# A change to a kernel

A Trainium2 kernel in Tile. Each change is traced through the code before it is run; then its result is given, and at the end why.

## The inputs

From the reference program:

~~~python
D_MODEL = 1024
BATCH = 1
SEQ = 256
DEPTH = 2
CHUNK = 64
MIX_WIDTH = D_MODEL
RWKV_HEADS = 8
RWKV_HEAD_DIM = 64
RWKV_WIDTH = RWKV_HEADS * RWKV_HEAD_DIM
DECAY_LORA = 64
ICL_LORA = 64
GATE_LORA = 128
RWKV_IN = 3 * RWKV_WIDTH + DECAY_LORA + ICL_LORA + GATE_LORA
RET_HEADS = 4
RET_QK_DIM = 64
RET_V_DIM = 128
RET_QK_WIDTH = RET_HEADS * RET_QK_DIM
RET_V_WIDTH = RET_HEADS * RET_V_DIM
RET_IN = 2 * RET_QK_WIDTH + 2 * RET_V_WIDTH
PROJ_WIDTH = RWKV_IN + RET_IN
D_FF = 2816
ROPE_BASE = 10000.0
NORM_EPS = 1e-6
LN_X_EPS = 64e-5
kernel_name = "hybrid_rwkv7_retnet_macaron_trunk"
_drawn_inputs = setup_inputs
def setup_inputs(seed: int = 0) -> dict:
    key = jax.random.key(seed)
    ks = jax.random.split(key, 32)
    f32 = jnp.float32
    def nrm(k, shape, scale):
        return jax.random.normal(k, shape, f32) * scale
    decay_speed = -7.0 + 5.0 * jnp.linspace(0.0, 1.0, RWKV_WIDTH, dtype=f32) ** 0.85 + 0.5
    return {
        "x": nrm(ks[0], (BATCH, SEQ, D_MODEL), 1.0),
        "ffn1_norm": 1.0 + nrm(ks[1], (DEPTH, D_MODEL), 0.1),
        "ffn1_w_gate": nrm(ks[2], (DEPTH, D_MODEL, D_FF), D_MODEL ** -0.5),
        "ffn1_w_up": nrm(ks[3], (DEPTH, D_MODEL, D_FF), D_MODEL ** -0.5),
        "ffn1_w_down": nrm(ks[4], (DEPTH, D_FF, D_MODEL), D_FF ** -0.5),
        "mix_norm": 1.0 + nrm(ks[5], (DEPTH, D_MODEL), 0.1),
        "w_in": nrm(ks[6], (DEPTH, D_MODEL, PROJ_WIDTH), D_MODEL ** -0.5),
        "shift_mu": jax.random.uniform(ks[7], (DEPTH, RWKV_IN), f32),
        "w0": decay_speed[None, :] + nrm(ks[8], (DEPTH, RWKV_WIDTH), 0.1),
        "w_lora_up": nrm(ks[9], (DEPTH, DECAY_LORA, RWKV_WIDTH), 0.1),
        "a0": nrm(ks[10], (DEPTH, RWKV_WIDTH), 0.1),
        "a_lora_up": nrm(ks[11], (DEPTH, ICL_LORA, RWKV_WIDTH), 0.5 * ICL_LORA ** -0.5),
        "g_lora_up": nrm(ks[12], (DEPTH, GATE_LORA, RWKV_WIDTH), GATE_LORA ** -0.5),
        "k_k": 0.85 + nrm(ks[13], (DEPTH, RWKV_WIDTH), 0.05),
        "k_a": 1.0 + nrm(ks[14], (DEPTH, RWKV_WIDTH), 0.05),
        "r_k": nrm(ks[15], (DEPTH, RWKV_HEADS, RWKV_HEAD_DIM), 0.1),
        "ln_x_w": 1.0 + nrm(ks[16], (DEPTH, RWKV_WIDTH), 0.1),
        "ln_x_b": nrm(ks[17], (DEPTH, RWKV_WIDTH), 0.01),
        "w_out": nrm(ks[18], (DEPTH, MIX_WIDTH, D_MODEL), MIX_WIDTH ** -0.5),
        "ffn2_norm": 1.0 + nrm(ks[19], (DEPTH, D_MODEL), 0.1),
        "ffn2_w_gate": nrm(ks[20], (DEPTH, D_MODEL, D_FF), D_MODEL ** -0.5),
        "ffn2_w_up": nrm(ks[21], (DEPTH, D_MODEL, D_FF), D_MODEL ** -0.5),
        "ffn2_w_down": nrm(ks[22], (DEPTH, D_FF, D_MODEL), D_FF ** -0.5),
        "final_norm": 1.0 + nrm(ks[23], (D_MODEL,), 0.1),
    }
def setup_inputs(seed=0):
    import zlib
    import numpy as np
    out = dict(_drawn_inputs(seed))
    spreads = {}
    factors = {'k_k': 3.041, 'ln_x_b': 8.0}
    for name, (base, spread) in spreads.items():
        noise = np.random.default_rng([zlib.crc32(name.encode()), seed]).standard_normal(out[name].shape)
        drawn = base * np.exp(spread * noise) if base else spread * noise
        out[name] = __import__('jax').numpy.asarray(drawn.astype(out[name].dtype))
    for name, factor in factors.items():
        out[name] = (out[name] * factor).astype(out[name].dtype)
    return out
~~~

## The kernel

This version passes the check below. Parts that the changes do not touch are left out, as marked.

~~~python
import math
from contextlib import ExitStack
import numpy as np
import concourse.bass as bass
import concourse.tile as tile
from concourse import mybir
from concourse._compat import with_exitstack
F32 = mybir.dt.float32
F32R = mybir.dt.float32r
BF16 = mybir.dt.bfloat16
AF = mybir.ActivationFunctionType
ALU = mybir.AluOpType
AX = mybir.AxisListType
PSUM = bass.MemoryType.PSUM
D = 1024
S = 256
P = 128
NT = S // P
KD = D // P
DFF = 2816
NB = DFF // 256
# ... lines 22 to 35 stand in the diff
RH = 4
# ... lines 37 to 60 stand in the diff
        elif len(shape) == 4:
            v = v.rearrange("p (a b c) -> p a b c", a=shape[1], b=shape[2])
        return v
class Trunk:
    def __init__(self, ctx, tc, x, w, vecs, lora, fgain, consts, out):
        self.tc, self.nc = tc, tc.nc
        self.x_d, self.w_d, self.out_d = x, w, out
        self.vecs_d, self.lora_d = vecs, lora
        cp = ctx.enter_context(tc.tile_pool(name="const", bufs=1))
# ... lines 70 to 90 stand in the diff
        nc.gpsimd.memset(self.scan[:, ::CH], 0.0)
        self.fg_d = fgain
        self.rings, self.nsmall = {}, C_SCAN + 256
        self.nhalf = self.few(8, "nhalf")
        nc.vector.memset(self.nhalf, -0.5)
        self.ident = self.c[:, C_ID:C_ID + P]
# ... lines 97 to 106 stand in the diff
        if name not in self.rings:
            self.rings[name] = [0, self.nsmall]
            self.nsmall += n * bufs
            assert self.nsmall <= NBASE
        ring = self.rings[name]
        c = ring[1] + n * (ring[0] % bufs)
        ring[0] += 1
        return self.c[:, c:c + n]
    def layer_vecs(self, l):
        nc = self.nc
        self.v = self.few(NVEC, "vec", 2)
        nc.scalar.dma_start(self.v, self.vecs_d[l])
        self.hv = self.few(22, "hvec", 2)
        nc.vector.tensor_scalar(self.hv[:, 0:14], self.v[:, V_MU:V_MU + 14], -1.0, 1.0, op0=ALU.mult, op1=ALU.add)
        nc.vector.tensor_scalar(self.hv[:, 14:22], self.v[:, V_W0:V_W0 + 8], 0.5, None, op0=ALU.mult)
        self.layer = l
# ... lines 123 to 140 stand in the diff
        nc.tensor.matmul(ps, lhsT=ah, rhs=wl, start=False, stop=False)
        nc.tensor.matmul(ps, lhsT=al, rhs=wh, start=False, stop=stop)
    def split(self, hi, lo, src):
        nc = self.nc
        nc.scalar.activation(hi, src, AF.Copy)
        nc.vector.tensor_tensor(lo, src, hi.bitcast(F32), op=ALU.subtract)
    def rms(self, t, name):
        nc = self.nc
        junk = self.A.get([P, D], "junk", BF16)
        ss = self.few(1, "ss", 4)
        nc.scalar.activation(junk, self.x[t], AF.Square, accum_out=ss)
        ms = self.few(1, "ms", 4)
        nc.vector.tensor_scalar(ms, ss, 1.0 / D, EPS, op0=ALU.mult, op1=ALU.add)
# ... lines 154 to 163 stand in the diff
                k = 4 * g + j
                nc.tensor.transpose(ps[:, j, :], self.x[t][:, k * P:(k + 1) * P], self.ident)
# ... lines 166 to 172 stand in the diff
        self.norm_T(t, col)
        xh, xl, R = self.xh[t], self.xl[t], self.R[t]
        hts = []
        def to_features(hh):
            tr = self.ptr.tile([P, 2, P], F32, name="tr")
            for j in range(2):
                nc.tensor.transpose(tr[:, j, :], hh[:, j * P:(j + 1) * P], self.ident)
            ht = self.A.get([P, 2, 2, P], "ht", F32R)
            self.split(ht[:, 0], ht[:, 1], tr)
            hts.append(ht)
        hh = None
        for b in range(NB):
            ps = self.pgu.tile([P, 512], F32, name="gu")
            for k in range(KD):
                wh, wl = self.weights(base + 2 * b + k // 4, 512 * (k % 4), 512)
# ... lines 188 to 199 left out
        acc = [(self.ppr, self.pch)[t].tile([P, 512], F32, name=("pre", "ch")[t]) for _ in range(2)]
        for b in range(NB):
# ... lines 202 to 204 left out
            for m, (j, n) in enumerate(order):
                wh, wl = self.weights(base + 2 * NB + b, 1024 * j + 512 * n, 512)
# ... lines 207 to 218 left out
    def proj_block(self, t, base, blk):
        h0 = 0 if blk == 0 else 1 + 2 * (blk - 1)
        width = 256 if blk == 0 else 512
        per = 2048 // width
        ps = self.pgu.tile([P, 512], F32, name="gu")
        for h in range(KD // per):
            for j in range(per):
                k = per * h + j
                wh, wl = self.weights(base + h0 + h, width * j, width)
                self.mm3(ps[:, :width], self.xh[t][:, k, :], self.xl[t][:, k, :], wh, wl, k == 0, k == KD - 1)
                if width * (j + 1) % 1024 == 0 and k < KD - 1:
                    yield None
        yield ps
    def shifted(self, t, ps, nblk, mu, stream):
        nc, A = self.nc, self.A
        tok = A.get([P, nblk * P], "tok")
        nc.scalar.activation(tok, ps[:, :nblk * P], AF.Copy, scale=self.R[t])
        tr = self.ptr.tile([P, nblk, P], F32, name="tr")
        for j in range(nblk):
            nc.tensor.transpose(tr[:, j, :], tok[:, j * P:(j + 1) * P], self.ident)
        if t == 0:
            last = self.few(nblk, f"last{stream}").unsqueeze(2)
# ... lines 241 to 244 left out
        for j in range(nblk):
            nc.scalar.activation(d[:, j, :], tr[:, j, :], AF.Copy, scale=self.hv[:, mu + j:mu + j + 1])
            nc.vector.scalar_tensor_tensor(d[:, j, 1:], tr[:, j, 0:P - 1], self.v[:, V_MU + mu + j:V_MU + mu + j + 1],
                                           d[:, j, 1:], op0=ALU.mult, op1=ALU.add)
        if t == 1:
            nc.vector.tensor_tensor(d[:, :, 0:1], d[:, :, 0:1], self.last[stream], op=ALU.add)
        return d
    def vb(self, off, n=P):
        return bc(self.v[:, off:off + 4], [P, 4, n])
    def half_sigmoid(self, out, ps, col):
        nc = self.nc
# ... lines 256 to 270 stand in the diff
        nc.vector.tensor_scalar(m0[:, 1, :], m0[:, 1, :], 0.5, 0.5, op0=ALU.mult, op1=ALU.add)
        zw = self.ppr.tile(full, F32, name="pre")
        za = self.ppr.tile(full, F32, name="pre")
        zg = self.ppr.tile(full, F32, name="pre")
        lw, lg = self.lora
        for p in range(NPAIR):
            nc.tensor.matmul(zw[:, p, :], lhsT=lw[0:64, p * P:(p + 1) * P], rhs=m0[0:64, 0, :], start=True, stop=True)
        for p in range(NPAIR):
            nc.tensor.matmul(za[:, p, :], lhsT=lw[64:128, p * P:(p + 1) * P], rhs=m0[64:128, 0, :], start=True, stop=True)
        for p in range(NPAIR):
            nc.tensor.matmul(zg[:, p, :], lhsT=lg[:, p * P:(p + 1) * P], rhs=m0[:, 1, :], start=True, stop=True)
        sw = A.get(full, "sw")
        self.half_sigmoid(sw, zw, 14)
        a = A.get(full, "a")
        self.half_sigmoid(a, za, 18)
        g = A.get(full, "g")
        ACT(g, zg, AF.Copy)
# ... lines 288 to 307 stand in the diff
        sq = A.get(full, "sq")
        ACT(sq, kk, AF.Square)
        ssp = self.ptr.tile([P, 8], F32, name="tr")
        for p in range(NPAIR):
            nc.tensor.matmul(ssp[:, 2 * p:2 * p + 2], lhsT=sq[:, p, :], rhs=self.c[:, C_SEL:C_SEL + 2], start=True, stop=True)
        ssm = self.few(8, "ssm", 4)
        nc.vector.tensor_scalar(ssm, ssp, 1e-24, None, op0=ALU.max)
        rs = self.few(8, "rs", 4)
        nc.gpsimd.tensor_tensor(rs, ssm, self.nhalf, op=ALU.pow)
        ACT(sq.rearrange("p a (b c) -> p (a b) c", b=2), bc(rs, [P, 8, HD]), AF.Copy)
        rb = self.ptr.tile(full, F32, name="tr")
        for p in range(NPAIR):
            nc.tensor.transpose(rb[:, p, :], sq[:, p, :], self.ident)
        TT(kk, kk, rb, op=ALU.mult)
        kh = A.get(full, "kh")
        STT(kh, a, -1.0, self.vb(V_KA), op0=ALU.add, op1=ALU.mult)
        STT(kh, kh, 1.0, k, op0=ALU.add, op1=ALU.mult)
        TT(a, kk, a, op=ALU.mult)
        bk, ar = [], []
        ipv = ip.rearrange("p (a j) b -> p a j b", j=2)
        prv = pr.rearrange("p (a j) b -> p a j b", j=2)
        def ck(v, j):
# ... lines 330 to 383 stand in the diff
        bps = self.ptr.tile(full, F32, name="tr")
        for p in range(NPAIR):
# ... lines 386 to 412 stand in the diff
        full = [P, 4, P]
        n = 16
        d1 = self.dp.tile([64, n * n], F32, name="d1")
        d2 = self.dp.tile([64, n * n], F32, name="d2")
        quads = "(a b) (s i) -> (b s) a i"
        nc.sync.dma_start(d1.rearrange(quads, b=8, s=n), dg.rearrange("q j p i -> q (j p) i"))
# ... lines 419 to 428 left out
        for w in (2, 4, 8):
            sh = [64, w, w, w]
            for step in range(2):
                for b in range(0, n, 2 * w):
# ... lines 433 to 435 left out
                    lo, hi = slice(b, b + w), slice(b + w, b + 2 * w)
                    left = m[:, lo, hi] if step == 0 else xi[:, lo, lo]
                    right = xi[:, hi, hi] if step == 0 else y
                    TT(p3, left.unsqueeze(2).to_broadcast(sh),
                       right.rearrange("u k j -> u j k").unsqueeze(1).to_broadcast(sh), op=ALU.mult)
                for b in range(0, n, 2 * w):
                    o = b // (2 * w) * w ** 3
                    p3 = prod[0:64, o:o + w ** 3].rearrange("u (i j k) -> u i j k", i=w, j=w)
                    y = yi[:, o // w:o // w + w * w].rearrange("u (i j) -> u i j", i=w)
                    nc.vector.tensor_reduce(y if step == 0 else xi[:, b:b + w, b + w:b + 2 * w], p3, axis=AX.X, op=ALU.add)
# ... lines 446 to 451 stand in the diff
        half = [P, NPAIR, HD]
        tt = []
# ... lines 454 to 473 stand in the diff
                for b in range(0, P, 2 * w):
                    c = b % 64
                    nc.vector.tensor_copy(ei[b:b + w, :, b + w:b + 2 * w], els[j][b:b + w, :, c + w:c + 2 * w])
                ps = mm4(ei, tn[j])
# ... lines 478 to 545 stand in the diff
        nc.vector.tensor_reduce(vr, ysq, axis=AX.X, op=ALU.add)
# ... lines 547 to 566 stand in the diff
        qk = A.get([P, 8, HD], "qk")
        nc.scalar.activation(qk, ps.rearrange("p (a b) -> p a b", a=8), AF.Copy, scale=self.R[t])
        cos = self.c[:, C_COS + 32 * t:C_COS + 32 * t + 32].unsqueeze(1).to_broadcast([P, 16, 32])
        sin = self.c[:, C_SIN + 32 * t:C_SIN + 32 * t + 32].unsqueeze(1).to_broadcast([P, 8, 32])
        rot = A.get([P, 8, HD], "rot")
        TT(rot.rearrange("p a (h b) -> p (a h) b", h=2), qk.rearrange("p a (h b) -> p (a h) b", h=2), cos, op=ALU.mult)
        tmp = A.get([P, 8, HD], "rtmp")
        TT(tmp[:, :, 0:32], qk[:, :, 32:64], sin, op=ALU.mult)
        TT(tmp[:, :, 32:64], qk[:, :, 0:32], sin, op=ALU.mult)
        TT(rot[:, :, 0:32], rot[:, :, 0:32], tmp[:, :, 0:32], op=ALU.subtract)
        TT(rot[:, :, 32:64], rot[:, :, 32:64], tmp[:, :, 32:64], op=ALU.add)
        tr = self.ptr.tile([P, 4, P], F32, name="tr")
        rf = rot.rearrange("p a b -> p (a b)")
        for j in range(4):
# ... lines 581 to 586 stand in the diff
        nc.vector.tensor_scalar(hr, self.R[t], 0.5, None, op0=ALU.mult)
        th = A.get([P, 512], "th")
        nc.scalar.activation(th, ps, AF.Tanh, scale=hr)
# ... lines 590 to 597 stand in the diff
        rmask = self.c[:, C_RET:C_RET + 2 * RH * P].rearrange("p (d b m i) -> p d b m i", d=2, b=2, m=2)
        for jt in range(t + 1):
            for par in range(2):
                ps = self.ptr.tile([P, 2, P], F32, name="tr")
                q = slice(64 * par, 64 * par + 64)
                for m in range(2):
                    nc.tensor.matmul(ps[:, m, :], lhsT=self.qkT[jt][q, 2 + m, :],
                                     rhs=self.qkT[t][q, m, :], start=True, stop=True)
                s = A.get([P, 2, P], "sc")
                nc.vector.tensor_tensor(s, ps, rmask[:, t - jt, par], op=ALU.mult)
                sc[jt, par] = s
        o_ps = self.ptr.tile(full, F32, name="tr")
        for h in range(RH):
            for jt in range(t + 1):
                nc.tensor.matmul(o_ps[:, h, :], lhsT=sc[jt, h % 2][:, h // 2, :],
                                 rhs=self.rv[jt][:, h * P:(h + 1) * P], start=jt == 0, stop=jt == t)
        sq = A.get(full, "rsq")
        ss = self.few(RH, "rss", 4)
        for h in range(RH):
            nc.scalar.activation(sq[:, h, :], o_ps[:, h, :], AF.Square, accum_out=ss[:, h:h + 1])
        nc.vector.tensor_scalar(ss, ss, 1.0 / P, EPS, op0=ALU.mult, op1=ALU.add)
# ... lines 619 to 625 stand in the diff
            nc.tensor.transpose(tr[:, j, :], sq[:, j, :], self.ident)
        mh = A.get(full, "rh", F32R)
        ml = A.get(full, "rl", F32R)
        self.split(mh, ml, tr)
        self.mixr[t] = (mh, ml)
# ... lines 631 to 637 stand in the diff
                w = A.get([P, RW], "lora")
                nc.scalar.dma_start(w, self.lora_d[self.layer][:, i * RW:(i + 1) * RW])
                self.lora.append(w)
            self.qkT = {}
            self.rkb = A.get([P, 4, P], "rkb")
# ... lines 643 to 682 stand in the diff
        self.rms(t, 0)
        for n in range(2):
            s = slice(512 * n, 512 * n + 512)
            if len(self.fg) <= n:
                fg = self.A.get([P, 512], "fg")
                nc.scalar.dma_start(fg, self.fg_d[:, s].to_broadcast([P, 512]))
                self.fg.append(fg)
# ... lines 690 to 693 left out
    def stream(self, t, stages):
        for n, (kind, l) in enumerate(stages):
            base = l * PIECES
# ... lines 697 to 711 left out
    def run(self, stages, lag=LAG):
        a, b = self.stream(0, stages), self.stream(1, stages)
        for _ in range(lag):
            next(a)
        live = [a, b]
        while live:
            for s in list(live):
                if next(s, StopIteration) is StopIteration:
                    live.remove(s)
@with_exitstack
def hybrid_trunk(ctx, tc, x, w, vecs, lora, fgain, consts, out, stages=STAGES):
    Trunk(ctx, tc, x, w, vecs, lora, fgain, consts, out).run(stages)
def constants():
    f = np.float32
    c = np.zeros((P, NCONST), f)
# ... lines 727 to 740 stand in the diff
        c[:, C_COS + 32 * t:C_COS + 32 * t + 32] = np.cos(ang)
        c[:, C_SIN + 32 * t:C_SIN + 32 * t + 32] = np.sin(ang)
    lg = np.log(1.0 - 2.0 ** (-5.0 - np.arange(RH)))
    ret = np.zeros((P, 2, 2, 2, P), np.float64)
    j, ii = i[:, None], i[None, :]
    for h in range(RH):
        near = np.where(j // CH == ii // CH, np.exp(lg[h] * np.abs(ii - j)), np.where(j < ii, np.exp(lg[h] * (ii - j)), 0.0))
        ret[:, 0, h % 2, h // 2] = near * HD ** -0.5
# ... lines 749 to 756 left out
def gate_up(g, u):
    both = np.stack([g.reshape(2, 4, P, NB, 256), u.reshape(2, 4, P, NB, 256)], axis=4)
# ... lines 759 to 778 left out
        vecs.append(np.concatenate([cols(v) for v in (
            a["ffn1_norm"][l], a["mix_norm"][l], a["ffn2_norm"][l], mu, a["w0"][l], a["a0"][l], a["k_k"][l],
            a["k_a"][l], a["r_k"][l].reshape(-1), a["ln_x_w"][l], a["ln_x_b"][l])], axis=1))
# ... lines 782 to 785 left out
def launch(arrays, stages):
# ... lines 787 to 789 left out
    feeds, args = {}, []
    for name, v in arrays.items():
        v = np.ascontiguousarray(v)
        feeds[f"in_{name}"] = v
        args.append(nc.dram_tensor(f"in_{name}", v.shape, mybir.dt.from_np(v.dtype), kind="ExternalInput").ap())
    args.append(nc.dram_tensor("out", (NT, P, D), F32, kind="ExternalOutput").ap())
# ... lines 796 to 798 left out
~~~

## The check

Each version is built for the chip and then run in the instruction-level simulator with its race detector on. The run must end, and the outputs must be finite and agree with the reference within bounds. A version can fail by a data race, a semaphore race, a deadlock, NaN or inf, wrong values, a read of memory that it has not written, or a refusal by the build. The simulator fills memory that was never written with NaN and refuses most reads of bytes that still belong to an earlier tile. Tile gives a tile its slot at its first write; tiles of one tag take their slots in the order in which the code first writes them, while other ready work may be reordered; a deadlock over slots is found when the kernel is built.

## Change 1, to the kernel above

~~~diff
--- before.py
+++ after.py
@@ -22,14 +22,15 @@
 DEPTH = 2
 RW = 512
 HD = 64
-NRAW = 4
-NHL = 6
+NRAW = 3
+PB = (3, 3, 2, 2)
+NHL = (5, 4, 5, 6)
+FIRST = 2
 LAG = 2
-CHP = 0
-INVP = 0
-WAIT = (3, 5)
+PLAN = ("mkrqegRvJabcW...w", "mkrqegRvJabcW.....w")
 PAUSE = (1, 1)
 NPAIR = 4
+URGENT = {}
 BUFS = 8
 SIZE = {F32: 4, F32R: 4, BF16: 2}
 CH = 64
@@ -37,24 +38,34 @@
 EPS = 1e-6
 LNX_EPS = 64e-5
 KAPPA = math.exp(-0.5)
+PROJ = {"m": (0, "rwkv_decay"), "k": (1, "rwkv_key"), "r": (2, "rwkv_receptance"), "v": (3, "rwkv_value"),
+        "g": (4, "ret_gate"), "q": (5, "ret_qk"), "e": (6, "ret_value")}
 PIECES = 33 + 13 + 4 + 33
 V_F1, V_MIX, V_F2, V_MU, V_W0, V_A0, V_KK, V_KA, V_RK, V_LW, V_LB = 0, 8, 16, 24, 38, 42, 46, 50, 54, 58, 62
 NVEC = 66
-C_ID, C_MASK, C_ONES, C_CEN, C_SEL, C_COS, C_SIN, C_BLK, C_FOLD, C_RET = 0, 128, 256, 384, 512, 514, 578, 642, 714, 778
+C_ID, C_MASK, C_ONES, C_CEN, C_SEL, C_COS, C_SIN, C_BLK, C_RET = 0, 128, 320, 448, 576, 578, 642, 706, 778
 NCONST = C_RET + 2 * RH * P
 C_SCAN = NCONST
 NBASE = 2560
 STAGES = [(k, l) for l in range(DEPTH) for k in ("f1", "mix", "f2")] + [("out", 0)]
 def bc(ap, shape):
     return ap.unsqueeze(2).to_broadcast(shape)
+def urgent(f):
+    def g(self, t, *args):
+        ahead = URGENT.get(f.__name__, (0, 0))[t]
+        if not ahead:
+            return f(self, t, *args)
+        with self.tc.high_priority(offset=ahead):
+            return f(self, t, *args)
+    return g
 class Tiles:
     def __init__(self, pool):
         self.pool, self.n = pool, 0
-    def get(self, shape, name, dt=F32):
+    def get(self, shape, name, dt=F32, bufs=BUFS):
         self.n += 1
         elems = int(np.prod(shape[1:]))
         size = -(-elems // (2048 // SIZE[dt])) * (2048 // SIZE[dt])
-        t = self.pool.tile([P, size], dt, name=f"{name}_{self.n}", tag=name, bufs=BUFS)
+        t = self.pool.tile([P, size], dt, name=f"{name}_{self.n}", tag=name, bufs=bufs)
         v = t[:, :elems]
         if len(shape) == 3:
             v = v.rearrange("p (a b) -> p a b", a=shape[1])
@@ -70,21 +81,24 @@
         self.cp = cp
         self.sp = ctx.enter_context(tc.tile_pool(name="slots"))
         self.A = Tiles(self.sp)
-        self.rawp = ctx.enter_context(tc.tile_pool(name="raw", bufs=NRAW))
-        self.hlp = ctx.enter_context(tc.tile_pool(name="hl", bufs=NHL))
-        self.xtp = ctx.enter_context(tc.tile_pool(name="xt", bufs=1))
         self.dp = ctx.enter_context(tc.tile_pool(name="dram", bufs=2, space=bass.MemoryType.DRAM))
-        self.pgu = ctx.enter_context(tc.tile_pool(name="pgu", bufs=2, space=PSUM))
-        self.ptr = ctx.enter_context(tc.tile_pool(name="ptr", bufs=2, space=PSUM))
-        self.ppr = ctx.enter_context(tc.tile_pool(name="ppr", bufs=2, space=PSUM))
-        self.pch = ctx.enter_context(tc.tile_pool(name="pch", bufs=2, space=PSUM))
+        self.pgu = ctx.enter_context(tc.tile_pool(name="pgu", bufs=PB[0], space=PSUM))
+        self.ptr = ctx.enter_context(tc.tile_pool(name="ptr", bufs=PB[1], space=PSUM))
+        self.ppr = ctx.enter_context(tc.tile_pool(name="ppr", bufs=PB[2], space=PSUM))
+        self.pch = ctx.enter_context(tc.tile_pool(name="pch", bufs=PB[3], space=PSUM))
         nc = self.nc
-        self.x = []
+        base = cp.tile([P, NBASE + (4 + NRAW) * D], F32, name="base")
+        parts = cp.tile([P, NT, 2, KD, P], F32R, name="parts")
+        self.x, self.xh, self.xl = [], [], []
         for t in range(NT):
-            xt = cp.tile([P, D], F32, name=f"x{t}")
+            xt = base[:, NBASE + t * D:NBASE + t * D + D]
             nc.sync.dma_start(xt, x[t])
             self.x.append(xt)
-        self.c = cp.tile([P, NBASE], F32, name="consts")
+            self.xh.append(parts[:, t, 0])
+            self.xl.append(parts[:, t, 1])
+        self.c = base[:, :NBASE]
+        self.raw = base[:, NBASE + 4 * D:].rearrange("p (n i) -> p n i", n=NRAW)
+        self.nraw = 0
         nc.scalar.dma_start(self.c[:, :NCONST], consts)
         self.scan = self.c[:, C_SCAN:C_SCAN + 256].bitcast(BF16)
         nc.gpsimd.memset(self.scan, 1.0)
@@ -97,10 +111,9 @@
         self.npiece = 0
         self.wq = {}
         self.R = [None, None]
-        self.xh = [None, None]
-        self.xl = [None, None]
         self.fg = []
-        self.ei = [[cp.tile([P, NPAIR, P], F32, name=f"ei{i}{j}") for j in range(2)] for i in range(2)]
+        ei = base[:, NBASE + 2 * D:NBASE + 4 * D].rearrange("p (i j a b) -> p i j a b", i=2, j=2, a=NPAIR)
+        self.ei = [[ei[:, i, j] for j in range(2)] for i in range(2)]
         for x in self.ei[0] + self.ei[1]:
             nc.gpsimd.memset(x, 0.0)
     def few(self, n, name, bufs=1):
@@ -123,18 +136,24 @@
     def half(self, i, h):
         if (i, h) not in self.wq:
             nc = self.nc
-            raw = self.rawp.tile([P, 1024], F32, name="raw")
+            raw = self.raw[:, self.nraw % NRAW]
+            self.nraw += 1
             nc.sync.dma_start(raw, self.w_d[i][:, 1024 * h:1024 * h + 1024])
-            hi = self.hlp.tile([P, 1024], F32R, name="whi")
-            lo = self.hlp.tile([P, 1024], F32R, name="wlo")
-            nc.scalar.activation(hi, raw, AF.Copy)
-            nc.vector.tensor_tensor(lo, raw, hi.bitcast(F32), op=ALU.subtract)
-            self.wq[i, h] = (hi, lo)
+            kind = sum(i % PIECES >= b for b in (33, 33 + FIRST, 46, 50)) % 4
+            parts = []
+            for c in range(2):
+                hi = self.A.get([P, 512], f"whi{kind}", F32R, 2 * NHL[kind])
+                lo = self.A.get([P, 512], f"wlo{kind}", F32R, 2 * NHL[kind])
+                src = raw[:, 512 * c:512 * c + 512]
+                nc.scalar.activation(hi, src, AF.Copy)
+                nc.vector.tensor_tensor(lo, src, hi.bitcast(F32), op=ALU.subtract)
+                parts.append((hi, lo))
+            self.wq[i, h] = parts
         return self.wq[i, h]
     def weights(self, i, col, width):
         h, c = divmod(col, 1024)
-        hi, lo = self.half(i, h)
-        return hi[:, c:c + width], lo[:, c:c + width]
+        hi, lo = self.half(i, h)[c // 512]
+        return hi[:, c % 512:c % 512 + width], lo[:, c % 512:c % 512 + width]
     def mm3(self, ps, ah, al, wh, wl, start, stop):
         nc = self.nc
         nc.tensor.matmul(ps, lhsT=ah, rhs=wh, start=start, stop=False)
@@ -154,10 +173,10 @@
         r = self.few(1, f"R{t}", 2)
         nc.gpsimd.tensor_tensor(r, ms, self.nhalf[:, 0:1], op=ALU.pow)
         self.R[t] = r
+    @urgent
     def norm_T(self, t, col):
         nc = self.nc
-        xh = self.xtp.tile([P, KD, P], F32R, name=f"xh{t}")
-        xl = self.xtp.tile([P, KD, P], F32R, name=f"xl{t}")
+        xh, xl = self.xh[t], self.xl[t]
         for g in range(2):
             ps = self.ptr.tile([P, 4, P], F32, name="tr")
             for j in range(4):
@@ -166,7 +185,6 @@
             xg = self.A.get([P, 4, P], "xg")
             nc.vector.tensor_tensor(xg, ps, bc(self.v[:, col + 4 * g:col + 4 * g + 4], [P, 4, P]), op=ALU.mult)
             self.split(xh[:, 4 * g:4 * g + 4, :], xl[:, 4 * g:4 * g + 4, :], xg)
-        self.xh[t], self.xl[t] = xh, xl
         self.rms(t, col)
     def ffn(self, t, col, base, pause=()):
         nc = self.nc
@@ -256,15 +274,12 @@
         for p in range(NPAIR):
             nc.scalar.activation(out[:, p, :], ps[:, p, :], AF.Tanh, scale=0.5, bias=self.hv[:, col + p:col + p + 1])
         nc.vector.tensor_scalar(out, out, 0.5, 0.5, op0=ALU.mult, op1=ALU.add)
-    def pre_rwkv(self, t, base):
-        nc, A = self.nc, self.A
+    @urgent
+    def rwkv_decay(self, t, ps):
+        nc, A, z = self.nc, self.A, self.z[t]
         TT, ACT, STT = nc.vector.tensor_tensor, nc.scalar.activation, nc.vector.scalar_tensor_tensor
         full = [P, 4, P]
         e, o = slice(0, 64), slice(64, 128)
-        gen = self.proj_block(t, base, 0)
-        for ps in gen:
-            if ps is None:
-                yield
         m0 = self.shifted(t, ps, 2, 0, 0)
         ACT(m0[0:64, 0, :], m0[0:64, 0, :], AF.Tanh)
         ACT(m0[:, 1, :], m0[:, 1, :], AF.Tanh, scale=0.5)
@@ -288,20 +303,21 @@
         cs = A.get([P, 512], "cs")
         nc.vector.tensor_tensor_scan(cs, self.scan, sw.rearrange("p a b -> p (a b)"), 0.0,
                                      op0=ALU.mult, op1=ALU.add)
-        pr = A.get([P, 8, CH + 1], "pr")
-        nc.gpsimd.memset(pr[:, :, 0:1], 1.0)
+        pr = A.get([P, 8, CH], "pr")
         csv = cs.rearrange("p (a b) -> p a b", a=8)
-        ACT(pr[:, :, 1:], csv, AF.Exp, scale=-KAPPA)
+        ACT(pr, csv, AF.Exp, scale=-KAPPA)
         ip = A.get([P, 8, CH], "ip")
         ACT(ip, csv, AF.Exp, scale=KAPPA)
-        pc = self.few(16, f"pc{t}")[0:64].rearrange("p (a b) -> p a b", b=2)
-        for h, q in enumerate((e, o)):
-            ACT(pc[:, :, h], pr[q, :, CH], AF.Copy)
-        yield
-        gen = self.proj_block(t, base, 1)
-        for ps in gen:
-            if ps is None:
-                yield
+        pc = self.few(8, f"pc{t}")
+        ACT(pc, pr[:, :, CH - 1], AF.Copy)
+        z.update(a=a, g=g, pr=pr, ip=ip, pc=pc.rearrange("q (a j) -> q a j", j=2))
+    @urgent
+    def rwkv_key(self, t, ps):
+        nc, A, z = self.nc, self.A, self.z[t]
+        TT, ACT, STT = nc.vector.tensor_tensor, nc.scalar.activation, nc.vector.scalar_tensor_tensor
+        full = [P, 4, P]
+        e, o = slice(0, 64), slice(64, 128)
+        a, pr, ip = z["a"], z["pr"], z["ip"]
         k = self.shifted(t, ps, 4, 2, 1)
         kk = A.get(full, "kk")
         TT(kk, k, self.vb(V_KK), op=ALU.mult)
@@ -330,54 +346,60 @@
             return v.rearrange("p a (j b) -> p a j b", j=2)[:, :, j, :]
         for j in range(2):
             bkj = A.get(full, "bk")
-            TT(bkj[:, :, 0:64], ck(a, j), ipv[:, :, j, :], op=ALU.mult)
-            TT(bkj[:, :, 64:128], ck(kh, j), ipv[:, :, j, :], op=ALU.mult)
+            for q, x in ((e, a), (o, kh), (e, kh), (o, a)):
+                c = 64 if x is kh else 0
+                c = 64 - c if q is e else c
+                TT(bkj[q, :, c:c + 64], ck(x, j)[q], ipv[q, :, j, :], op=ALU.mult)
             bk.append(bkj)
             arj = A.get(full, "ar")
-            STT(arj[:, :, 0:64], ck(kk, j), -1.0, prv[:, :, j, 0:CH], op0=ALU.mult, op1=ALU.mult)
+            c = 64 - 64 * j
+            STT(arj[:, :, c + 1:c + 64], ck(kk, j)[:, :, 1:], -1.0, prv[:, :, j, 0:CH - 1], op0=ALU.mult, op1=ALU.mult)
+            ACT(arj[:, :, c:c + 1], ck(kk, j)[:, :, 0:1], AF.Copy, scale=-1.0)
             ar.append(arj)
-        yield
-        gen = self.proj_block(t, base, 2)
-        for ps in gen:
-            if ps is None:
-                yield
+        z.update(kh=kh, bk=bk, ar=ar, prv=prv, ck=ck)
+    @urgent
+    def rwkv_receptance(self, t, ps):
+        nc, A, z = self.nc, self.A, self.z[t]
+        TT, ACT, STT = nc.vector.tensor_tensor, nc.scalar.activation, nc.vector.scalar_tensor_tensor
+        full = [P, 4, P]
+        e, o = slice(0, 64), slice(64, 128)
+        kh, bk, ar, prv, ck = z["kh"], z["bk"], z["ar"], z["prv"], z["ck"]
         r = self.shifted(t, ps, 4, 6, 2)
         for j in range(2):
-            TT(ar[j][:, :, 64:128], ck(r, j), prv[:, :, j, 1:CH + 1], op=ALU.mult)
-        qp, bkt, els, lws = [], [], [], []
+            TT(ar[j][:, :, 64 * j:64 * j + 64], ck(r, j), prv[:, :, j, :], op=ALU.mult)
+        bkt, els, lbs, kls = [], [], [], []
         misc = A.get([P, 512], "misc")
         dg = misc[:, 0:128].rearrange("q (j p i) -> q j p i", j=2, p=NPAIR)
-        el2 = A.get([P, 2, NPAIR, 64], "el")
-        mask = self.c[:, C_MASK:C_MASK + P].unsqueeze(1).to_broadcast(full)
         for j in range(2):
-            lw2 = []
-            el = el2[:, j]
-            qq = A.get(full, "qp")
-            nc.gpsimd.memset(qq[e, :, 64:128], 0.0)
-            nc.gpsimd.memset(qq[o, :, 0:64], 0.0)
+            m = C_MASK + 64 - 64 * j
+            mask = self.c[0:64, m:m + P].unsqueeze(1).to_broadcast([64, NPAIR, P])
+            gps = []
             for h, q in enumerate((e, o)):
                 gp = self.ptr.tile(full, F32, name="tr")
                 for p in range(NPAIR):
                     nc.tensor.matmul(gp[:, p, :], lhsT=bk[j][q, p, :], rhs=ar[j][q, p, :], start=True, stop=True)
-                lw = A.get(full, "lw")
-                TT(lw, gp, mask, op=ALU.mult)
-                ACT(el[q], lw[e, :, 0:64], AF.Copy)
-                ACT(qq[q, :, 64 * h:64 * h + 64], lw[e, :, 64:128], AF.Copy)
-                ACT(lw[e], ar[j][q], AF.Copy)
-                lw2.append(lw)
-            qp.append(qq)
+                gps.append(gp)
+            lb, kl = A.get(full, "lb"), A.get(full, "kl")
+            TT(lb[o], gps[0][o], mask, op=ALU.mult)
+            TT(lb[e], gps[1][e], mask, op=ALU.mult)
+            TT(kl[e], gps[0][e], mask, op=ALU.mult)
+            TT(kl[o], gps[1][o], mask, op=ALU.mult)
+            lbs.append(lb)
+            kls.append(kl)
+            el = lb[:, :, 64 - 64 * j:128 - 64 * j]
             els.append(el)
-            lws.append(lw2)
             ld = A.get([P, NPAIR, 4, 16], "ld")
             TT(ld, el.rearrange("q p (b i) -> q p b i", b=4),
                self.c[:, C_BLK + 8:C_BLK + 72].rearrange("q (b i) -> q b i", b=4).unsqueeze(1).to_broadcast([P, NPAIR, 4, 16]),
                op=ALU.mult)
             nc.vector.tensor_reduce(dg[:, j], ld.rearrange("q p b i -> q p i b"), axis=AX.X, op=ALU.add)
+            bs = A.get(full, "bs")
+            TT(bs, bk[j], bc(z["pc"][:, :, j], full), op=ALU.mult)
             tr = self.ptr.tile(full, F32, name="tr")
             for p in range(NPAIR):
-                nc.tensor.transpose(tr[:, p, :], bk[j][:, p, :], self.ident)
-            bt = A.get([P, NPAIR, 2, HD], "bkt")
-            ACT(bt, tr.rearrange("q p (h d) -> q p h d", h=2), AF.Copy)
+                nc.tensor.transpose(tr[:, p, :], bs[:, p, :], self.ident)
+            bt = A.get([P, NPAIR, P], "bkt")
+            ACT(bt, tr, AF.Copy)
             bkt.append(bt)
         bn = A.get(full, "bn")
         TT(bn, r, kh, op=ALU.mult)
@@ -386,27 +408,31 @@
             nc.tensor.matmul(bps[:, p, :], lhsT=self.rkb[:, p, :], rhs=bn[:, p, :], start=True, stop=True)
         bo = A.get(full, "bo")
         ACT(bo, bps, AF.Copy)
-        if INVP:
-            with self.tc.high_priority(offset=INVP):
-                tts = self.inverse(t, els, dg, misc)
-        else:
-            tts = self.inverse(t, els, dg, misc)
-        yield
-        gen = self.proj_block(t, base, 3)
-        for ps in gen:
-            if ps is None:
-                yield
+        xc = self.inverse(t, els, dg, misc)
+        z.update(lbs=lbs, kls=kls, bkt=bkt, els=els, bo=bo, xc=xc)
+    @urgent
+    def rwkv_value(self, t, ps):
+        nc, A, z = self.nc, self.A, self.z[t]
+        TT, ACT = nc.vector.tensor_tensor, nc.scalar.activation
+        g, bo = z["g"], z["bo"]
+        full = [P, 4, P]
         v = self.shifted(t, ps, 4, 10, 3)
         tr = self.ptr.tile(full, F32, name="tr")
         for p in range(NPAIR):
             nc.tensor.matmul(tr[:, p, :], lhsT=v[:, p, :], rhs=self.c[:, C_CEN:C_CEN + P], start=True, stop=True)
-        vt = A.get([P, NPAIR, 2, HD], "vt")
-        ACT(vt, tr.rearrange("q p (h d) -> q p h d", h=2), AF.Copy)
+        uvs = []
+        for j in range(2):
+            uv = A.get([P, NPAIR, 2, HD], "uv")
+            for h, q in enumerate((slice(0, 64), slice(64, 128))):
+                nc.gpsimd.memset(uv[q, :, 1 - h, :], 0.0)
+                ACT(uv[q, :, h, :], tr[64 * j:64 * j + 64, :, 64 * h:64 * h + 64], AF.Copy)
+            uvs.append(uv)
         TT(v, bo, v, op=ALU.mult)
         TT(v, v, self.vb(V_LB), op=ALU.add)
         TT(v, v, g, op=ALU.mult)
         TT(g, g, self.vb(V_LW), op=ALU.mult)
-        self.pre[t] = (lws, qp, tts, bkt, vt, v, g, pc)
+        z.update(uvs=uvs, v=v)
+    @urgent
     def inverse(self, t, els, dg, misc):
         nc, A = self.nc, self.A
         TT, ACT = nc.vector.tensor_tensor, nc.scalar.activation
@@ -446,6 +472,13 @@
         nc.sync.dma_start(d2, xi.rearrange("u s i -> u (s i)"))
         xc = misc[:, 128:256].rearrange("q (j p i) -> q j p i", j=2, p=NPAIR)
         nc.sync.dma_start(xc.rearrange("q j p i -> q (j p) i"), d2.rearrange(quads, b=8, s=n))
+        return xc
+    @urgent
+    def merge(self, t):
+        nc, A, n = self.nc, self.A, 16
+        els, xc = self.z[t]["els"], self.z[t]["xc"]
+        TT, ACT = nc.vector.tensor_tensor, nc.scalar.activation
+        full = [P, 4, P]
         sel = self.c[:, C_SEL:C_SEL + 2].unsqueeze(1).unsqueeze(3).to_broadcast([P, NPAIR, 2, HD])
         near = self.c[:, C_BLK + 8:C_BLK + 72:16].unsqueeze(1).unsqueeze(3).to_broadcast([P, NPAIR, 4, n])
         every = self.c[:, C_BLK:C_BLK + 8].unsqueeze(1).unsqueeze(3).to_broadcast([P, NPAIR, 8, n])
@@ -454,20 +487,21 @@
         def mm4(lhs, rhs):
             ps = self.ppr.tile(half, F32, name="pre")
             for p in range(NPAIR):
-                nc.tensor.matmul(ps[:, p, :], lhsT=lhs[:, p, :], rhs=rhs if rhs.shape[1] == HD else rhs[:, p, :],
-                                 start=True, stop=True)
+                nc.tensor.matmul(ps[:, p, :], lhsT=lhs[:, p, :], rhs=rhs[:, p, :], start=True, stop=True)
             return ps
+        def turn(out, x):
+            nc.vector.transpose(out.rearrange("q p j -> q (p j)"), x.rearrange("q p j -> q (p j)"))
         tc, tn = [], []
         for j in range(2):
             tt.append(A.get(full, "tt"))
             TT(tt[j].rearrange("q p (b i) -> q p b i", b=8), xc[:, j].unsqueeze(2).to_broadcast([P, NPAIR, 8, n]),
                every, op=ALU.mult)
-            tc.append(A.get(half, "tc"))
+            both = A.get([P, 2, NPAIR, HD], "tc")
+            tc.append(both[:, 0])
+            tn.append(both[:, 1])
             TT(tc[j].rearrange("q p (b i) -> q p b i", b=4), xc[:, j].unsqueeze(2).to_broadcast([P, NPAIR, 4, n]),
                near, op=ALU.mult)
-        for j in range(2):
-            tn.append(A.get(half, "tn"))
-            ACT(tn[j], mm4(tt[j], self.c[:, C_FOLD:C_FOLD + HD]), AF.Copy)
+            turn(tn[j], tc[j])
         for i, w in enumerate((16, 32)):
             for j in range(2):
                 ei = self.ei[i][j]
@@ -478,68 +512,72 @@
                 x1 = A.get([P, NPAIR, 2, HD], "x1")
                 TT(x1, ps.unsqueeze(2).to_broadcast([P, NPAIR, 2, HD]), sel, op=ALU.mult)
                 x1 = x1.rearrange("q p h d -> q p (h d)")
-                if i == 0:
-                    x1c = A.get(half, "x1c")
-                    ACT(x1c, ps, AF.Copy)
-                    ps = mm4(tt[j], x1c)
-                    TT(tn[j], ps, tn[j], op=ALU.add)
                 ps = mm4(x1, tc[j])
                 if i == 0:
                     TT(tc[j], ps, tc[j], op=ALU.add)
+                    turn(tn[j], tc[j])
                 else:
                     for r in (0, 64):
                         q = slice(r, r + 64)
                         TT(tt[j][q, :, q], ps[q], tc[j][q], op=ALU.add)
-        return tt
-    def chain(self, t):
-        nc, A = self.nc, self.A
+        self.z[t]["tts"] = tt
+    @urgent
+    def chain(self, t, j):
+        nc, A, z = self.nc, self.A, self.z[t]
+        assert self.nchunk == 2 * t + j
+        self.nchunk += 1
         TT, ACT = nc.vector.tensor_tensor, nc.scalar.activation
-        full, pvd = [P, 4, P], [P, NPAIR, 2, HD]
+        pvd, half = [P, NPAIR, 2, HD], [P, NPAIR, HD]
         e, o = slice(0, 64), slice(64, 128)
-        lws, qp, tts, bkt, vt, bo, g, pc = self.pre[t]
-        y = A.get([P, 2, NPAIR, HD], "y")
-        for j in range(2):
-            c = 2 * t + j
-            src = slice(64 * j, 64 * j + 64)
-            if c == 0:
-                sv = A.get(pvd, "sv")
-                nc.gpsimd.memset(sv[e], 0.0)
-                self.sv = sv
-            sv = self.sv
-            uv = A.get(pvd, "uv")
-            for dst in (sv, uv):
-                ACT(dst[o], vt[src], AF.Copy)
-            wy = self.pch.tile(pvd, F32, name="ch")
+        lb, kl, tt, bt, uv, ar = (z[n][j] for n in ("lbs", "kls", "tts", "bkt", "uvs", "ar"))
+        if j == 0:
+            z["y"] = A.get(pvd, "y")
+        y = z["y"]
+        c = 2 * t + j
+        at, rt = slice(64 - 64 * j, 128 - 64 * j), slice(64 * j, 64 * j + 64)
+        wy = self.pch.tile(pvd, F32, name="ch")
+        for p in range(NPAIR):
+            nc.tensor.matmul(wy[:, p], lhsT=kl[:, p, :], rhs=uv[:, p], start=p == 0, stop=c == 0 and p == NPAIR - 1)
+        if c > 0:
             for p in range(NPAIR):
-                for h in range(2):
-                    nc.tensor.matmul(wy[:, p, h, :], lhsT=lws[j][h][:, p, :], rhs=sv[:, p, h, :], start=True, stop=True)
-            wt = A.get([P, NPAIR, HD], "wt")
-            ACT(wt[e], wy[e, :, 0, :], AF.Copy)
-            ACT(wt[o], wy[e, :, 1, :], AF.Copy)
-            yp = A.get([P, NPAIR, HD], "yp")
-            ACT(yp[e], wy[o, :, 0, :], AF.Copy)
-            ACT(yp[o], wy[o, :, 1, :], AF.Copy)
-            u = self.pch.tile([P, NPAIR, HD], F32, name="ch")
-            for p in range(NPAIR):
-                nc.tensor.matmul(u[:, p, :], lhsT=tts[j][:, p, :], rhs=wt[:, p, :], start=True, stop=True)
-            ACT(uv[e, :, 0, :], u[e], AF.Copy)
-            ACT(uv[e, :, 1, :], u[o], AF.Copy)
-            ACT(wt, u, AF.Copy)
+                nc.tensor.matmul(wy[:, p], lhsT=ar[:, p, :], rhs=self.sv[:, p], start=False, stop=p == NPAIR - 1)
+            if c < 3:
+                kept = A.get(pvd, "kept")
+                for h, q in enumerate((e, o)):
+                    TT(kept[q, :, h, :], self.sv[q, :, h, :], bc(z["pc"][q, :, j], [64, NPAIR, HD]), op=ALU.mult)
+        wt = A.get(half, "wt")
+        ACT(wt[e], wy[at, :, 1, :], AF.Copy)
+        nc.vector.tensor_copy(wt[o], wy[at, :, 0, :])
+        u = self.pch.tile(half, F32, name="ch")
+        for p in range(NPAIR):
+            nc.tensor.matmul(u[:, p, :], lhsT=tt[:, p, :], rhs=wt[:, p, :], start=True, stop=True)
+        ACT(uv[e, :, 1, :], u[e], AF.Copy)
+        nc.vector.tensor_copy(uv[o, :, 0, :], u[o])
+        if c < 3:
             sn = self.pch.tile(pvd, F32, name="ch")
             for p in range(NPAIR):
-                nc.tensor.matmul(sn[:, p, :, :], lhsT=bkt[j][:, p, :, :], rhs=uv[:, p, :, :], start=True, stop=True)
-            if c < 3:
-                nsv = A.get(pvd, "sv")
-                for h, q in enumerate((e, o)):
-                    TT(nsv[e, :, h, :], sn[q, :, h, :], sv[e, :, h, :], op=ALU.add)
-                pcb = pc.rearrange("q (a j) h -> q a j h", j=2)[:, :, j, :]
-                TT(nsv[e], nsv[e], pcb.unsqueeze(3).to_broadcast([64, NPAIR, 2, HD]), op=ALU.mult)
-                self.sv = nsv
-            yq = self.pch.tile([P, NPAIR, HD], F32, name="ch")
-            for p in range(NPAIR):
-                nc.tensor.matmul(yq[:, p, :], lhsT=qp[j][:, p, :], rhs=wt[:, p, :], start=True, stop=True)
-            TT(y[:, j], yq, yp, op=ALU.add)
-        yf = y.rearrange("q j p d -> q (j p) d")
+                nc.tensor.matmul(sn[:, p], lhsT=bt[:, p, :], rhs=uv[:, p], start=True, stop=True)
+            nsv = A.get(pvd, "sv")
+            for h, q in enumerate((e, o)):
+                nc.gpsimd.memset(nsv[q, :, 1 - h, :], 0.0)
+                if c == 0:
+                    nc.vector.tensor_copy(nsv[q, :, h, :], sn[q, :, h, :])
+                else:
+                    TT(nsv[q, :, h, :], sn[q, :, h, :], kept[q, :, h, :], op=ALU.add)
+            self.sv = nsv
+        ACT(y[rt], wy[rt], AF.Copy)
+        yq = self.pch.tile(pvd, F32, name="ch")
+        for p in range(NPAIR):
+            for h, q in enumerate((o, e)):
+                nc.tensor.matmul(yq[rt, p, h, :], lhsT=lb[q, p, rt], rhs=uv[q, p, h, :], start=True, stop=True)
+        TT(y[rt], yq[rt], y[rt], op=ALU.add)
+    @urgent
+    def chain_out(self, t):
+        nc, A, z = self.nc, self.A, self.z[t]
+        TT, ACT = nc.vector.tensor_tensor, nc.scalar.activation
+        full = [P, 4, P]
+        y, bo, g = z["y"], z["v"], z["g"]
+        yf = y.rearrange("q p h d -> q (p h) d")
         ysq = A.get([P, 8, HD], "ysq")
         ACT(ysq, yf, AF.Square)
         vr = self.few(8, "yvar", 4)
@@ -547,20 +585,18 @@
         nc.vector.tensor_scalar(vr, vr, 1.0 / HD, LNX_EPS, op0=ALU.mult, op1=ALU.add)
         rv = self.few(8, "yrs", 4)
         nc.gpsimd.tensor_tensor(rv, vr, self.nhalf, op=ALU.pow)
-        yn = A.get(pvd, "yn")
-        for j in range(2):
-            dst = slice(64 * j, 64 * j + 64)
-            for h, q in enumerate((e, o)):
-                TT(yn[dst, :, h, :], y[q, j], bc(rv[q, 4 * j:4 * j + 4], [64, NPAIR, HD]), op=ALU.mult)
+        yn = A.get([P, 8, HD], "yn")
+        TT(yn, yf, bc(rv, [P, 8, HD]), op=ALU.mult)
         tr = self.pch.tile(full, F32, name="ch")
         for p in range(NPAIR):
-            nc.tensor.transpose(tr[:, p, :], yn[:, p].rearrange("q h d -> q (h d)"), self.ident)
+            nc.tensor.transpose(tr[:, p, :], yn[:, 2 * p:2 * p + 2].rearrange("q h d -> q (h d)"), self.ident)
         TT(g, tr, g, op=ALU.mult)
         TT(g, g, bo, op=ALU.add)
         mh = A.get(full, "mh", F32R)
         ml = A.get(full, "ml", F32R)
         self.split(mh, ml, g)
         self.mixw[t] = (mh, ml)
+    @urgent
     def ret_qk(self, t, ps):
         nc, A = self.nc, self.A
         TT = nc.vector.tensor_tensor
@@ -581,6 +617,7 @@
             nc.tensor.transpose(tr[:, j, :], rf[:, j * P:(j + 1) * P], self.ident)
         self.qkT[t] = A.get([P, 4, P], "qkT")
         nc.scalar.activation(self.qkT[t], tr, AF.Copy)
+    @urgent
     def ret_gate(self, t, ps):
         nc, A = self.nc, self.A
         hr = self.few(1, "hr", 4)
@@ -590,8 +627,14 @@
         gg = A.get([P, 512], "gg")
         nc.scalar.activation(gg, ps, AF.Copy, scale=hr)
         nc.vector.scalar_tensor_tensor(th, th, 1.0, gg, op0=ALU.add, op1=ALU.mult)
-        return th
-    def ret_core(self, t, th):
+        self.th[t] = th
+    @urgent
+    def ret_value(self, t, ps):
+        rv = self.A.get([P, 512], "rv")
+        self.nc.scalar.activation(rv, ps, AF.Copy, scale=self.R[t])
+        self.rv[t] = rv
+    @urgent
+    def ret_core(self, t):
         nc, A = self.nc, self.A
         full = [P, 4, P]
         sc = {}
@@ -619,7 +662,7 @@
         rr = self.few(RH, "rrs", 4)
         nc.gpsimd.tensor_tensor(rr, ss, self.nhalf[:, 0:RH], op=ALU.pow)
         for h in range(RH):
-            nc.vector.scalar_tensor_tensor(sq[:, h, :], o_ps[:, h, :], rr[:, h:h + 1], th[:, h * P:(h + 1) * P],
+            nc.vector.scalar_tensor_tensor(sq[:, h, :], o_ps[:, h, :], rr[:, h:h + 1], self.th[t][:, h * P:(h + 1) * P],
                                            op0=ALU.mult, op1=ALU.mult)
         tr = self.ptr.tile(full, F32, name="tr")
         for j in range(RH):
@@ -631,7 +674,7 @@
     def mix(self, t, base):
         nc, A = self.nc, self.A
         if t == 0:
-            self.last, self.pre = {}, {}
+            self.nchunk, self.last, self.z, self.th = 0, {}, [{}, {}], {}
             self.mixw, self.mixr, self.rv = {}, {}, {}
             self.lora = []
             for i in range(2):
@@ -643,40 +686,36 @@
             nc.vector.tensor_tensor(self.rkb, self.c[:, C_ONES:C_ONES + P].unsqueeze(1).to_broadcast([P, 4, P]),
                                     self.vb(V_RK), op=ALU.mult)
         self.norm_T(t, V_MIX)
-        yield from self.pre_rwkv(t, base)
-        if CHP:
-            with self.tc.high_priority(offset=CHP):
-                self.chain(t)
-        else:
-            self.chain(t)
-        for blk in (4, 5, 6):
-            for ps in self.proj_block(t, base, blk):
-                if ps is None:
-                    yield
-            if blk == 4:
-                th = self.ret_gate(t, ps)
-            elif blk == 5:
-                self.ret_qk(t, ps)
+        for step in PLAN[t]:
+            if step in PROJ:
+                blk, then = PROJ[step]
+                for ps in self.proj_block(t, base, blk):
+                    if ps is None:
+                        yield
+                getattr(self, then)(t, ps)
+                yield
+            elif step == ".":
+                yield
+            elif step == "J":
+                self.merge(t)
+            elif step in "ab":
+                self.chain(t, "ab".index(step))
+            elif step == "c":
+                self.chain_out(t)
+            elif step == "R":
+                self.ret_core(t)
             else:
-                rv = A.get([P, 512], "rv")
-                nc.scalar.activation(rv, ps, AF.Copy, scale=self.R[t])
-                self.rv[t] = rv
-                self.ret_core(t, th)
-            yield
-        for half in range(2):
-            mh, ml = (self.mixr, self.mixw)[half][t]
-            for n in range(2):
-                ps = self.pgu.tile([P, 512], F32, name="gu")
-                for k in range(4):
-                    wh, wl = self.weights(base + 13 + 2 * half + n, 512 * k, 512)
-                    self.mm3(ps, mh[:, k, :], ml[:, k, :], wh, wl, k == 0, k == 3)
-                    if k == 1:
-                        yield
-                s = slice(512 * n, 512 * n + 512)
-                nc.vector.tensor_tensor(self.x[t][:, s], ps, self.x[t][:, s], op=ALU.add)
-                yield
-            if half == 0:
-                for _ in range(WAIT[t]):
+                half = "Ww".index(step)
+                mh, ml = (self.mixr, self.mixw)[half][t]
+                for n in range(2):
+                    ps = self.pgu.tile([P, 512], F32, name="gu")
+                    for k in range(4):
+                        wh, wl = self.weights(base + 13 + 2 * half + n, 512 * k, 512)
+                        self.mm3(ps, mh[:, k, :], ml[:, k, :], wh, wl, k == 0, k == 3)
+                        if k == 1:
+                            yield
+                    s = slice(512 * n, 512 * n + 512)
+                    nc.vector.tensor_tensor(self.x[t][:, s], ps, self.x[t][:, s], op=ALU.add)
                     yield
     def final(self, t):
         nc = self.nc
@@ -727,14 +766,14 @@
     i = np.arange(P)
     c[:, C_ID:C_ID + P] = np.eye(P, dtype=f)
     r, q = i[:, None] % 64, i[None, :] % 64
-    c[:, C_MASK:C_MASK + P] = np.where(i[None, :] < 64, r < q, r <= q)
+    for n in range(3):
+        c[:, C_MASK + 64 * n:C_MASK + 64 * n + 64] = (r <= q if n == 1 else r < q)[:, :64]
     same = (i[:, None] // 64) == (i[None, :] // 64)
     c[:, C_ONES:C_ONES + P] = same
     c[:, C_CEN:C_CEN + P] = np.eye(P) - same / 64.0
     c[:, C_SEL:C_SEL + 2] = (i[:, None] // 64) == np.arange(2)[None, :]
     c[:, C_BLK:C_BLK + 8] = (i[:, None] // 16) == np.arange(8)[None, :]
     c[:, C_BLK + 8:C_BLK + 72] = (i[:, None] // 16 % 4) == (np.arange(64)[None, :] // 16)
-    c[:, C_FOLD:C_FOLD + 64] = r == np.arange(64)[None, :]
     inv = (f(1.0) / (f(10000.0) ** np.linspace(0.0, 1.0, 32, dtype=f))).astype(f)
     for t in range(NT):
         ang = ((i + P * t).astype(f)[:, None] * inv[None, :]).astype(f)
~~~

### Trace

1. The hunks in order.
- Constants: `NRAW` 4→3, `PB = (3, 3, 2, 2)`, `NHL` becomes a tuple, `FIRST`, `PLAN`, `URGENT = {}`.
- `PROJ` table; `C_MASK` widens to 192 columns, `C_FOLD` goes; `urgent` wrapper; `Tiles.get` takes `bufs`.
- `__init__`: pools `raw`, `hl`, `xt` removed; PSUM pools take `bufs=PB[i]`; `x`, `c`, `raw` become views of one tile `base`; `xh`, `xl` views of `parts`.
- `ei` becomes a view of `base`.
- `half`, `weights`: raw ring by hand; tags `whi{kind}`, `wlo{kind}`, 512 wide.
- `norm_T` (two hunks): writes `parts`.
- `pre_rwkv` splits into four stages; `pr` loses its column of ones; `pc` is [P, 8].
- `bk` swapped per partition half; `ar` columns depend on `j`.
- `lb`, `kl`, `bs` replace `lw`, `qq`, `el2`.
- `uv` built in `rwkv_value`; `inverse` returns `xc`; `merge` is new and uses `nc.vector.transpose`.
- `chain(t, j)` and `chain_out` rewritten on tag `ch`.
- Retention functions pass `self.th`; `ret_value` is new.
- `mix` follows `PLAN`.
- `constants`: three mask blocks.

2. PSUM space: do the new ring sizes fit? The Trainium skill, "PSUM — Partial Sum Buffer", gives 8 banks of 2 KiB per partition, 16 KiB in all. Each pool has one tag:
- `pgu`: `tile([P, 512], F32, name="gu")`, 2048 bytes, one bank.
- `ptr`: name `tr`, largest [P, 4, P] fp32, 2048 bytes.
- `ppr`: name `pre`, [P, 512] or `full`, 2048 bytes.
- `pch`: name `ch`, `pvd` = 4·2·64 fp32, 2048 bytes.

The passing version had `bufs=2` four times: 8 banks, 16384 bytes, all of PSUM. Now `bufs=PB[0]` to `PB[3]` gives 3 + 3 + 2 + 2 = 10 banks, 20480 bytes, which is 4096 over. All four pools are entered on `ctx` in `__init__`, so they live together, and every tag is still used: `gu` in `proj_block`, `tr` in `norm_T`, `pre` in `mm4`, `ch` in `chain`. No printed line shrinks a tile or drops a pool.

One count pulls the other way. `rwkv_decay` takes three `pre` tiles from a ring of 2; that is slot reuse, since `zg` takes the slot of `zw` after `half_sigmoid(sw, zw, 14)`, so `bufs` acts as a real slot count for PSUM. For SBUF the count disagrees with the chip: `BUFS = 8` on some forty tags of 2 KiB is about 640 KiB against 224 KiB, in code that passes. The pool `slots` is opened with no `bufs`, and by that count the per-tile `bufs` there cannot be a fixed reservation. The PSUM pools differ in that they state `bufs` at the pool. Read as a reservation, ten banks do not fit in eight. Read as a cap, as `slots` must be, nothing overflows. The printed lines do not show the allocator, so this stays a strong suspicion of a refusal, and the remaining steps matter.

3. Constants. `C_RET = 778`, `NCONST = 778 + 1024 = 1802`, `nsmall` starts at 2058, leaving 502 columns below `NBASE = 2560`. The `pc` rings shrink from 16 to 8. `C_BLK = 706` plus 72 ends at 778. The mask offset `m` is 192 for j=0 (blocks 1, 2: `<=`, then `<`) and 128 for j=1 (`<`, then `<=`). For j=0 `ar` holds r in columns 0:64 and −kk in 64:128; for j=1 the reverse. The masks match both layouts.

4. `base` layout. x at 2560 and 3584, `ei` at 4608 to 6656, `raw` 6656 to 9728 = 2560 + 7·1024. The ranges are disjoint. `raw` slots run 0, 1, 2, 0; the fourth DMA rewrites slot 0 of a tile whose earlier readers were traced in `half` before it, which is a write-after-read that Tile's access history covers.

5. Weight rings. `kind` for piece 0 is 0, for 33 is 1, for 35 is 2, for 46 is 3, for 50 is 4 % 4 = 0. Each `half` takes two tiles per tag, in rings of `2 * NHL[kind]`. Kind 1 holds pieces 33 and 34 (block 0 and half of block 1): four halves, eight tiles, ring 8, an exact fit. For the other kinds stream 1 trails by `LAG = 2` plus pauses; the `ffn` and `stream` lines that fix this distance are left out.

6. Operand legality in `rwkv_receptance`. `TT(lb[o], gps[0][o], mask)` has one PSUM input and one SBUF input at partition 0, so no pair of SBUF inputs differs in start partition. In `bkj`, `ck(x, j)[q]` and `ipv[q]` share `q`. `kept` and `nsv` use the same `q` on every operand. GpSimd memsets touch `uv` and `nsv`, both SBUF. Legal throughout.

7. Who writes what is newly read? `bkj`: the four trips give (e, a) c=64, (o, kh) c=64, (e, kh) c=0, (o, a) c=0, all four quarters. `arj`: columns c+1 to c+64, column c, then the other half from r. `uv`: memset and copy fill both halves on both `q`. `self.sv` is read only for `c > 0`, after `nsv` is fully written at c=0. `kept` is written and read on `[q, :, h, :]` for c = 1, 2. `y[rt]` is written at j=0 and j=1 before `chain_out`. Each read has its writer.

8. Accumulation in `wy`. `start=p == 0` clears the bank's bits once; p = 1..3 find their columns clear and overwrite; the `ar` matmuls with `start=False` add. The same skill page names this idiom for groups with disjoint columns, and p·128 are disjoint. The sum is right.

9. `yq`: do two row tiles share a bank? `matmul(yq[rt, p, h, :], lhsT=lb[q, p, rt], rhs=uv[q, p, h, :])` with `q` in `(o, e)`. For p=0: h=0 uses row tile 64, h=1 row tile 0, both writing partitions `rt` of the one bank of `yq`, back to back on TensorE. That page states that different row tiles may not access one bank at the same time and that software has to synchronise them; queue order alone does not. The decay matmuls avoid this with separate tiles `zw`, `za`, and so does `gp` per `h`. Here one tile serves both, first at t=0, j=0 of layer 0. This is a PSUM bank conflict, met if the kernel builds.

10. `turn`. The Trainium skill, "VectorE: DVE Perf Modes", says the DVE transpose works on 32×32 blocks only. `tc[j]` row q is nonzero in block `q // 16 % 4` of its 64 columns, inside the 32-block on its own diagonal, at first and after the w=16 merge, so the blockwise transpose suffices. `assert self.nchunk == 2 * t + j` needs stream 0's `ab` before stream 1's `a`; both plans are equal up to there and stream 0 leads.

11. Weighing. Two faults stand. The ten PSUM banks of step 2 are met at build, on every schedule, before anything runs, provided pool `bufs` reserves slots; the SBUF count leaves doubt on that. The row-tile conflict in `yq` of step 9 arises only in a run and ranks second. The forecast is a refusal by the build for lack of PSUM space, with the bank conflict next in line.

Verdict before the run: the build refuses it (chance of passing: 14 in 100).

### Result

The version failed with a data race.

~~~text
PsumBankConflict: PSUM bank conflict (core 0): PE WRITE(ch_3101) and the earlier PE WRITE(ch_3101) both use PSUM bank 6, partitions 0-31, and nothing orders them: the earlier instruction is PE instruction #1437 and engine PE is only synchronized with PE instructions through #1424. PSUM collision: two Tensor Engine matmuls from different row tiles (stationary operands at SBUF partitions 64 and 0, tiling mode 64x64) write the same PSUM bank quadrant (partitions 0-63 and 0-63) without ordering. The PE array runs different row tiles of one tiling mode concurrently; on trn2 this is NRT error 1004 (PSUM_COLLISION) at 4 or more fp32 columns per matmul and silently wrong sums at 1-2 columns.
Prior Instruction I-3102 :  PE Matmult out=[dt.float32@ch_3101_set:[[512, 64], [1, 64]]] in=[dt.float32@uv_524_2976_set+32768:[[512, 64], [1, 64]], dt.float32@lb_401_2260_set+32768:[[512, 64], [1, 64]]] start_tensor_calc=True stop_tensor_calc=True tile_size=(64, 64) tile_position=(64, 0) 
Current Instruction I-3103 :  PE Matmult out=[dt.float32@ch_3101_set+64:[[512, 64], [1, 64]]] in=[dt.float32@uv_524_2976_set+64:[[512, 64], [1, 64]], dt.float32@lb_401_2260_set:[[512, 64], [1, 64]]] start_tensor_calc=True stop_tensor_calc=True tile_size=(64, 64) tile_position=(0, 0) 
~~~

## Trying a fix

Step 9 found it: I-3102 (position (64, 0), `uv`/`lb` at `o`) and I-3103 (position (0, 0)) both write `ch_3101`, bank 6, unordered. Each head needs its own `yq` tile. The `gp`, `zw`/`za` and retention `ps` tiles already keep one row tile each.

~~~diff
--- before.py
+++ after.py
@@ -567,9 +567,9 @@
             self.sv = nsv
         ACT(y[rt], wy[rt], AF.Copy)
-        yq = self.pch.tile(pvd, F32, name="ch")
-        for p in range(NPAIR):
-            for h, q in enumerate((o, e)):
-                nc.tensor.matmul(yq[rt, p, h, :], lhsT=lb[q, p, rt], rhs=uv[q, p, h, :], start=True, stop=True)
-        TT(y[rt], yq[rt], y[rt], op=ALU.add)
+        for h, q in enumerate((o, e)):
+            yq = self.pch.tile(half, F32, name="ch")
+            for p in range(NPAIR):
+                nc.tensor.matmul(yq[rt, p, :], lhsT=lb[q, p, rt], rhs=uv[q, p, h, :], start=True, stop=True)
+            TT(y[rt, :, h, :], yq[rt], y[rt, :, h, :], op=ALU.add)
     @urgent
     def chain_out(self, t):
~~~

Each `yq` tile now receives four matmuls from one row tile only, and live tiles never share a bank; reuse of a slot waits for the add that reads it. The `ch` ring stays at 2: each chunk has one more tile, but each is read before the next must exist, so no deadlock is expected. The adds cover both heads of `y[rt]`. The remaining risk is a later fault in chunks 1 to 3 that the stop hid. Chance of passing: 83 in 100.

The patched version passed the check.

The run confirms step 9's cause: with one tile per head, the check passes, though the patched version was not run on a chip. The patch cures the fault, since the two row tiles no longer write one bank. It keeps the whole change and gives up the single add over both heads; each chunk draws one more tile from the `ch` ring of 2. The try's "each is read before the next must exist" does not fit `wy`: `ACT(y[rt], wy[rt], AF.Copy)` stands after the matmuls into `u` and `sn`. Two slots still suffice, since `u` is read out before `sn` is written and `wy` before the first `yq`. No other printed place needs mending.

## Why change 1 failed

The rule comes from the message and from the Trainium skill, "PSUM — Partial Sum Buffer": TensorE writes from different row tiles of one tiling mode into one bank × quadrant, without ordering, collide, with error 1004 from 4 fp32 columns up. These matmuls write 64, so a chip would be harmed too. Before the change, the `yq` matmul took `lhsT=qp[j][:, p, :]` over all 128 partitions, a single row tile.

The trace in hindsight. Step 9 holds; t=0 of layer 0 is likely. Steps 2 and 11 went wrong. Step 2 concluded "so `bufs` acts as a real slot count for PSUM", but three `pre` tiles in a ring of 2 show only a cap, not a reservation. Step 11 then ranked ten banks first, "provided pool `bufs` reserves slots", which was never checked.

The printed code already held a count against it, which step 2 itself formed: `BUFS = 8` on some forty tags, about 640 KiB against 224 KiB, in passing code. That count is low, since the printed `get` calls name more than fifty such tags, over 800 KiB, which makes the case stronger. The conflict in `yq` rested on printed lines alone and held on every schedule, so it deserved first rank. The kernel built with `PB = (3, 3, 2, 2)`, and the patched version keeps it, so that fault does not exist. The allocator is not printed. The recounted numbers of steps 3, 4, 5 and 7 hold.

To carry over. When a change slices `lhsT` and `rhs` into row tiles, such as partition halves, check that matmuls from different row tiles of one tiling mode do not write the same 32-partition quadrant of one PSUM bank without a wait or an explicit drain; a PSUM tile for each row tile settles it. Rank such a conflict above a `bufs` total whose meaning a count in the passing code already puts in doubt.
